# A change to a kernel

A Trainium2 kernel in raw Bass. Each change is traced through the code before it is run; then its result is given, and at the end why.

## The inputs

From the reference program:

~~~python
D_MODEL = 1024
BATCH = 1
SEQ = 256
DEPTH = 1
GRID_W = 64
HEAD_DIM = 64
N_HEADS_DIL = 8
N_HEADS_NA = 8
WIDTH_DIL = N_HEADS_DIL * HEAD_DIM
WIDTH_NA = N_HEADS_NA * HEAD_DIM
DIL_PATTERNS = ((128, 1), (512, 4), (2048, 16))
QUERY_BLOCK = 64
NA_ROWS_MAX = 8
NA_COLS = 16
T5_BUCKETS = 32
T5_MAX_DISTANCE = 1024
D_FF = 2816
CONV_WIDTH = 3
RMS_EPS = 1e-6
IN_SPLITS = (WIDTH_DIL, WIDTH_DIL, WIDTH_DIL, WIDTH_NA, WIDTH_NA, WIDTH_NA, D_MODEL, D_MODEL)
IN_COLS = sum(IN_SPLITS)
DEPTH_2 = 2
MOBA_HEADS = 8
MOBA_BLOCK = 256
MOBA_TOPK = 3
SB_HEADS = 8
MLA_HEADS = 8
MLA_Q_LORA = 256
MLA_KV_LORA = 128
MLA_NOPE = 64
MLA_ROPE = 32
MLA_V = 64
MLA_QK = MLA_NOPE + MLA_ROPE
ROPE_THETA = 500000.0
PARTIAL_ROT = HEAD_DIM // 4
Q_BLOCK = 128
N_BRANCH = 3
BRANCH_W = 512
N_SUB = 3
EPS = 1e-6
MOBA_W = MOBA_HEADS * HEAD_DIM
SB_W = SB_HEADS * HEAD_DIM
SPLIT_1 = 3 * MOBA_W
SPLIT_2 = SPLIT_1 + 3 * SB_W
SPLIT_3 = SPLIT_2 + MLA_Q_LORA
SPLIT_4 = SPLIT_3 + MLA_KV_LORA
def setup_inputs(seed=0):
    out = dict(first_inputs(seed))
    for name, value in second_inputs(seed + 1).items():
        if name != "x":
            out[name + "_2"] = value
    return out
def setup_inputs(seed=0):
    import zlib
    import numpy as np
    out = dict(_drawn_inputs(seed))
    spreads = {}
    factors = {'g_mix': 5.625, 'g_ffn': 3.05, 'conv_b': 5.983, 'mla_q_norm_2': 5.852}
    for name, (base, spread) in spreads.items():
        noise = np.random.default_rng([zlib.crc32(name.encode()), seed]).standard_normal(out[name].shape)
        drawn = base * np.exp(spread * noise) if base else spread * noise
        out[name] = __import__('jax').numpy.asarray(drawn.astype(out[name].dtype))
    for name, factor in factors.items():
        out[name] = (out[name] * factor).astype(out[name].dtype)
    return out
~~~

## The kernel

This version passes the check below. Parts that the changes do not touch are left out, as marked.

~~~python
from contextlib import ExitStack
import numpy as np
import concourse.bass as bass
from concourse import mybir
F32 = mybir.dt.float32
F32R = mybir.dt.float32r
ACT = mybir.ActivationFunctionType
ALU = mybir.AluOpType
P = 128
SEQ = 256
D = 1024
KT = D // P
HEADS = 8
HD = 64
D_FF = 2816
FT = D_FF // P
FD = FT // 2
GRID_W = 64
ROWS = SEQ // GRID_W
LAYERS = 2
# ... lines 21 to 25 left out
CH = 16 * P
RAW = 3
# ... lines 28 to 33 stand in the diff
              + [f"branch.{n}.{h}" for n in range(2) for h in range(2)])
MIX_HEAD = ["moba." + n for n in QKV[:4]]
# ... lines 36 to 49 left out
NAMES = chunk_names()
AT = {n: c for c, n in enumerate(NAMES)}
CHUNKS = len(NAMES)
# ... lines 53 to 68 left out
    at = [-1] * ADA_START
# ... lines 70 to 87 left out
    at, out = 0, {}
# ... lines 89 to 96 left out
CCOL, NCCOL = columns(("ident", P), ("ones", P), ("causal", TRI))
# ... lines 98 to 103 left out
        self.count, self.seen = 0, {}
    def up(self, *labels, n=1):
        self.count += n
        for label in labels:
            self.seen[label] = self.count
        return self.sem, n
    def at(self, label):
        return self.sem, (1 if self.known is None else self.known[label])
def program(nc, d, known):
    with ExitStack() as ctx:
        def sb(name, shape, dt=F32, scope=ctx):
            return scope.enter_context(nc.sbuf_tensor(name, shape, dt))
        raw = sb("raw", [P, RAW, CH])
        sb("weight_shift", [P, 56])
        hi = [sb(f"hi{i}", [P, CH], F32R) for i in range(SPLIT)]
        lo = [sb(f"lo{i}", [P, CH], F32R) for i in range(SPLIT)]
# ... lines 120 to 122 left out
        h_hi = sb("h_hi", [P, KT, SEQ], F32R)
        h_lo = sb("h_lo", [P, KT, SEQ], F32R)
        work_all = sb("work", [P, 4, 2 * SEQ])
        work = [work_all[:, i, :] for i in range(4)]
# ... lines 127 to 132 left out
        mod = ada_out
        gain = sb("gain", [P, 2 * 8 + LAYERS * 24])
        post_gain = sb("post_gain", [P, LAYERS * 24])
        half_b = sb("half_b", [P, LAYERS, 24])
        eps = sb("eps", [P, 1])
        total = sb("total", [P, 2, 2])
        total_of_half = sb("total_of_half", [P, 2])
        factor = sb("factor", [P, 2])
# ... lines 141 to 143 left out
        with ExitStack() as scope:
            act_hi = sb("act_hi", [P, FT, SEQ], F32R, scope)
            act_lo = sb("act_lo", [P, FT, SEQ], F32R, scope)
            flat_f = sb("flat_f", [P, KT, SEQ], F32, scope)
# ... lines 148 to 153 stand in the diff
            br_lo = sb("br_lo", [P, 12, SEQ], F32R, scope)
            gates_a = sb("gates_a", [P, 12, SEQ], F32, scope)
            with ExitStack() as inner:
                gates_b = sb("gates_b", [P, 8, SEQ], F32, inner)
            lat = sb("lat", [P, 4, SEQ], F32, scope)
            lat_sq = sb("lat_sq", [P, 3, SEQ], F32, scope)
# ... lines 160 to 165 stand in the diff
            obr_lo = sb("obr_lo", [P, 8, SEQ], F32R, scope)
            ogates = sb("ogates", [P, 16, SEQ], F32, scope)
            bcon = sb("bcon", [P, NBCOL], F32, scope)
            bias = [sb(f"bias{i}", [P, 2 * SEQ], F32, scope) for i in range(3)]
# ... lines 170 to 172 left out
        att = ctx.enter_context(nc.psum_tensor("att", [P, 4, 512], F32))
# ... lines 174 to 177 left out
        def signal(name):
            signals[name] = Signal(ctx.enter_context(nc.semaphore(name)), name, known)
            return signals[name]
        s_cond_in, s_x_in, s_par_in, s_con_in = signal("cond_in"), signal("x_in"), signal("par_in"), signal("con_in")
        s_bcon_in, s_lpar_in, s_dcon_in = signal("bcon_in"), signal("lpar_in"), signal("dcon_in")
        s_arrived = [signal(f"arrived{i}") for i in range(RAW)]
        s_ada_in = [signal(f"ada_in{i}") for i in range(ADA_START)]
        s_bias_in = [signal(f"bias_in{i}") for i in range(3)]
        s_row_out, s_row_in, s_last_in = signal("row_out"), signal("row_in"), signal("last_in")
        s_cond_b_in = signal("cond_b_in")
        s_out_stored = signal("out_stored")
        s_eps_made = signal("eps_made")
        s_mm, s_scored, s_turned, s_pv = signal("mm"), signal("scored"), signal("turned"), signal("pv")
# ... lines 191 to 196 stand in the diff
        s_lo, s_taken_v, s_ada_used, s_mods = signal("lo"), signal("taken_v"), signal("ada_used"), signal("mods")
# ... lines 198 to 204 stand in the diff
        ident = con[:, CCOL["ident"]]
        ones = con[:, CCOL["ones"]]
        def two(ap):
            return ap.rearrange("p (a t) -> p a t", a=2)
# ... lines 209 to 228 left out
        def by_token(ap):
            return ap.rearrange("p a t -> p (a t)").rearrange("p (u n) -> p u n", u=2)
        def row_of(tag):
            if tag == "out":
                return flat2(oa[:, 8:12, :])
            return flat2(ra[:, 0:4, :]) if tag[2:] == "post1" else ffn_row[:]
        turned_at = [pt[:], nps[:], att[:, 0, :], att[:, 1, :]]
        def turned_tile(t):
            return work[t // 2][:, t % 2 * SEQ:(t % 2 + 1) * SEQ]
        def across(t):
            return turned_at[t // 2][:, t % 2 * SEQ:(t % 2 + 1) * SEQ]
# ... lines 240 to 284 left out
        def _(eng):
# ... lines 286 to 306 left out
            eng.dma_start(cs[:], d["cond"][:, D:2 * D].to_broadcast([P, D])).then_inc(*s_cond_b_in.up(1, n=16))
            turned_row("down", mod[:, 40:48])
            eng.dma_start(last_row[:], d["g_final"].to_broadcast([P, D])).then_inc(*s_last_in.up("g", n=16))
# ... lines 310 to 313 left out
            eng.wait_ge(*s_last_in.at("g"))
            eng.wait_ge(*s_row_in.at("1.post2"))
        @block.tensor
        def _(eng):
            mm = nc.tensor.matmul
            def three(out, w_hi, w_lo, a_hi, a_lo, start, stop, skip=False):
                mm(out, w_hi, a_hi, start=start, stop=False, skip_group_check=skip)
                mm(out, w_hi, a_lo, start=False, stop=False, skip_group_check=skip)
                return mm(out, w_lo, a_hi, start=False, stop=stop, skip_group_check=skip)
            def free_bank(unit):
                if unit in BEFORE:
# ... lines 325 to 344 stand in the diff
                out = free_bank((c, 0))
                s = c % SPLIT
# ... lines 347 to 351 left out
                ins.then_inc(*s_mm.up((c, 0), c))
            def branch(name):
                l, _, n, half = name.split(".")
# ... lines 355 to 358 left out
                eng.wait_ge(*s_lo.at(c))
# ... lines 360 to 381 left out
            def latent_kv(name):
# ... lines 383 to 385 left out
                for part in range(4):
# ... lines 387 to 396 left out
                    ins.then_inc(*s_mm.up((c, part), *([c] if part == 3 else [])))
            def chunk(name):
# ... lines 399 to 405 left out
                elif name.split(".")[-1][0] == "v":
                    tm(name)
# ... lines 408 to 439 stand in the diff
                        eng.wait_ge(*s_h.at((l + ".merged", t // 2)))
                by_rows(l + ".out", 4, h_hi, h_lo, ready)
            def down(stage):
                def ready(t):
                    eng.wait_ge(*s_act.at((stage, t)))
                by_rows(stage, FD, act_hi, act_lo, ready)
# ... lines 446 to 463 stand in the diff
                    kind, h = heads[s]
                    if s >= 2:
# ... lines 466 to 572 left out
            def mixing(l, heads, slots, extra):
                n = len(heads)
                scored = []
                for s in range(max(n + 2, len(slots))):
# ... lines 577 to 584 left out
                    if s in extra:
                        extra[s]()
# ... lines 587 to 614 stand in the diff
                fm(f"{l}.moba.q1")
                mixing(l, MIX_HEADS, MIX_SLOTS, {
# ... lines 617 to 626 stand in the diff
            act = nc.scalar.activation
            def split(c):
                if c >= CHUNKS:
                    return
                eng.wait_ge(*s_arrived[c % RAW].at(c))
                if c >= SPLIT:
                    eng.wait_ge(*s_mm.at(c - SPLIT))
                act(hi[c % SPLIT][:], raw[:, c % RAW, :], ACT.Copy).then_inc(*s_hi.up(c))
            def log_exp():
                nc.scalar.preload_act_table_set("natural_log_exp_and_others")
            def root(tag, a, total_at, rest):
                nc.scalar.drain()
# ... lines 639 to 651 stand in the diff
                        accum_out=total[:, 1, half:half + 1])
# ... lines 653 to 692 stand in the diff
                c = AT[name]
                bank = lin[:, BANK[(c, 0)], :]
                eng.wait_ge(*s_mm.at((c, 0)))
                if kind == "gate":
# ... lines 697 to 700 left out
                    else:
                        if k == 0:
                            eng.wait_ge(*s_halved.at(l))
                        for j in range(2):
                            ins = act(out[:, j, :], bank[:, j * SEQ:(j + 1) * SEQ],
                                      ACT.Identity if k < RAW_GATES else ACT.Tanh,
                                      bias=half_b[:, int(l), 2 * k + j:2 * k + j + 1], scale=0.5)
# ... lines 708 to 794 left out
            def silu_gate(stage, k):
                c = AT[f"{stage}.{k}"]
# ... lines 797 to 803 stand in the diff
            eng.dma_start(con[:], d["con"]).then_inc(*s_con_in.up("con", n=16))
# ... lines 805 to 807 left out
            eng.wait_ge(*s_eps_made.at("eps"))
            log_exp()
            for a in range(2):
                act(att[:, 2:4, :], two(x[:, a, :]), ACT.Square, accum_out=total[:, a, 0:1])
                root("norm1", a, 0, eps[:, 0:1])
                nc.scalar.drain()
                act(by_token(work_all)[:, a, :], x[:, a, :], ACT.Identity, scale=factor[:, a:a + 1]).then_inc(
# ... lines 815 to 819 left out
            for n in ("q0", "k0"):
                take(f"o.dil.{n}")
# ... lines 822 to 830 stand in the diff
                c = AT[f"o.up.{k}"]
                eng.wait_ge(*s_mm.at((c, 0)))
# ... lines 833 to 839 left out
                act(work[2 + k % 2][:, 0:SEQ], work[k % 2][:, SEQ:2 * SEQ], ACT.Gelu_apprx_tanh).then_inc(
                    *s_gated.up(("o.up", k)))
            eng.wait_ge(*s_cond_b_in.at(1))
# ... lines 843 to 851 stand in the diff
                    silu_gate(l + ".up0", k)
# ... lines 853 to 860 stand in the diff
                    take(f"{l}.moba.{n}")
                    split(AT[f"{l}.moba.{n}"] + SPLIT)
                def square_q():
                    nc.scalar.drain()
                    act(lat_sq[:, 0:2, :], lat[:, 0:2, :], ACT.Square).then_inc(
                        *s_squared.up((l + ".lat", 0)))
                def square_kv():
                    nc.scalar.drain()
                    act(lat_sq[:, 2, :], lat[:, 2, :], ACT.Square).then_inc(
                        *s_squared.up((l + ".lat", 1)))
                def latent_r():
# ... lines 872 to 874 left out
                    nc.scalar.drain()
                    act(rs[:], rs[:], ACT.Exp, scale=-0.5).then_inc(*s_r.up(l + ".lat"))
                def latent_first():
                    eng.wait_ge(*s_lat.at(l))
                    act(lat_hi, lat[:, 0:3, :], ACT.Copy).then_inc(*s_lat_hi.up(l))
                def tanh_of(k):
                    out = gate_tiles(l, 2 * k, 2)
                    nc.scalar.drain()
# ... lines 883 to 885 left out
                }, {
# ... lines 887 to 889 left out
                    17: [lambda: tanh_of(0)], 18: [lambda: tanh_of(1)], 19: [lambda: tanh_of(2)],
# ... lines 891 to 900 stand in the diff
                    silu_gate(l + ".up2", k)
# ... lines 902 to 908 stand in the diff
            tt, ts, stt = ve.tensor_tensor, ve.tensor_scalar, ve.scalar_tensor_tensor
            ada_done = []
            def split(c):
                if c >= CHUNKS:
                    return
# ... lines 914 to 919 stand in the diff
                ve.tensor_tensor_reduce(out=w, in0=w, in1=cs[:], scale=1.0, scalar=0.0,
                                        op0=ALU.mult, op1=ALU.add,
                                        accum_out=ada_out[:, h:h + 1]).then_inc(*s_ada_used.up(h))
# ... lines 923 to 927 left out
            def shift_and_gain(tag, a, b, g, out):
                assert a + 16 <= len(ada_done)
                ve.drain()
                tt(mod[:, a:a + 16], ada_out[:, a:a + 16], b, ALU.add)
                ve.drain()
                stt(out, mod[:, a + 8:a + 16], 1.0, g, ALU.add, ALU.mult).then_inc(*s_mods.up(tag))
                ve.drain()
# ... lines 935 to 939 left out
            def layer_post(l, s):
                a = ADA_ONCE + ADA_LAYER * int(l) + 24 * s + 16
                assert a + 8 <= len(ada_done)
                ve.drain()
                tt(mod[:, a:a + 8], ada_out[:, a:a + 8], lpar[:, int(l), 24 * s + 16:24 * s + 24], ALU.add)
                ve.drain()
# ... lines 946 to 948 left out
                ve.drain()
                ts(out, out, 1.0 if s == 1 else 0.5, None, ALU.mult).then_inc(*s_mods.up(f"row {l}.post{s}"))
            def gate_of(a, tag):
                assert a + 8 <= len(ada_done)
                ve.drain()
                tt(mod[:, a:a + 8], ada_out[:, a:a + 8], par[:, PCOL["b_ada"]][:, a:a + 8], ALU.add).then_inc(
                    *s_mods.up("row " + tag))
            def modulated(tag, g):
# ... lines 957 to 1021 stand in the diff
                if s >= 2:
                    eng.wait_ge(*s_turned.at((l, s - 2)))
                for t in range(2):
                    if kind in ("dil", "na"):
                        cols, add = slice(t * SEQ, (t + 1) * SEQ), bias[s % 3]
                    else:
                        cols, add = slice(t * P, (2 * t + 1) * P), con[:, CCOL["causal"]]
                    ins = ve.tensor_tensor_reduce(out=work[s % 2][:, cols], in0=att[:, s % 2, cols], in1=add[:, cols],
                                                  scale=1.0, scalar=3e38, op0=ALU.add, op1=ALU.min,
                                                  accum_out=mn[:, s % 2, t:t + 1])
# ... lines 1032 to 1200 left out
            ve.drain()
            mixing("o", ONCE_HEADS, "dil.v0", ONCE_SLOTS, {12: [lambda: gate_of(16, "out")]})
            shift_and_gain("o.1", 24, par[:, PCOL["b_ada"]][:, 24:40], par[:, PCOL["g_ffn"]], gain[:, 8:16])
# ... lines 1204 to 1234 stand in the diff
                for k in range(FT):
                    swiglu(l + ".up0", l + ".down0", k)
# ... lines 1237 to 1248 stand in the diff
                for i, name in enumerate(("q0", "k0", "v0")):
                    split(AT[f"{l}.moba.{name}"] + SPLIT)
# ... lines 1251 to 1253 left out
                mixing(l, MIX_HEADS, "moba.q1", MIX_SLOTS, {
                    0: [lambda: rotate_moba(l, "q1")], 1: [lambda: rotate_moba(l, "k1")], 8: [lambda: layer_post(l, 1)],
                    12: [lambda: latents(l), lambda: rotate_mla_k(l), lambda: latents_second(l)],
# ... lines 1257 to 1266 stand in the diff
                    swiglu(l + ".up2", l + ".down2", k)
# ... lines 1268 to 1280 stand in the diff
    f = np.float32
    t = np.arange(SEQ)
# ... lines 1283 to 1295 left out
    count = (np.abs(rel) <= 64) * 1 + (rel % 4 == 0) * 1 + (rel % 16 == 0) * 1
# ... lines 1297 to 1304 left out
        half = n_rot // 2
# ... lines 1306 to 1320 left out
    kk, n = w.shape
    return w.reshape(kk // P, P, n // P, P).transpose(2, 1, 0, 3)
def fm_chunks(w, order=None):
# ... lines 1324 to 1427 left out
~~~

## The check

Each version is built for the chip and then run in the instruction-level simulator with its race detector on. The run must end, and the outputs must be finite and agree with the reference within bounds. A version can fail by a data race, a semaphore race, a deadlock, NaN or inf, wrong values, a read of memory that it has not written, or a refusal by the build. The simulator fills memory that was never written with NaN and refuses most reads of bytes that still belong to an earlier tile.

## Change 1, to the kernel above

~~~diff
--- before.py
+++ after.py
@@ -28,6 +28,8 @@
 SPLIT = 3
 NADA = 3
 TRI = 3 * P
+HALF = CH // 2
+BR_SHIFT = 72
 QKV = ["q0", "k0", "v0", "q1", "k1", "v1"]
 ONCE_HEAD = ["dil." + n for n in QKV[:3]]
 ONCE_SLOTS = (["dil." + n for n in QKV[3:]] + ["na." + n for n in QKV] + [f"gate.{k}" for k in range(8)]
@@ -148,6 +150,7 @@
             ffn_row = sb("ffn_row", [P, D], F32, scope)
             last_row = sb("last_row", [P, D], F32, scope)
         with ExitStack() as scope:
+            sb("br_shift", [P, BR_SHIFT], F32, scope)
             ra = sb("ra", [P, 15, SEQ], F32, scope)
             rb = sb("rb", [P, 12, SEQ], F32, scope)
             br_hi = sb("br_hi", [P, 12, SEQ], F32R, scope)
@@ -160,6 +163,7 @@
             turn = sb("turn", [P, 2, SEQ], F32, scope)
             rs, lat_hi, lat_lo = turn, br_hi[:, 8:11, :], br_lo[:, 8:11, :]
         with ExitStack() as scope:
+            sb("obr_shift", [P, BR_SHIFT], F32, scope)
             oa = sb("oa", [P, 12, SEQ], F32, scope)
             ob = sb("ob", [P, 12, SEQ], F32, scope)
             obr_hi = sb("obr_hi", [P, 8, SEQ], F32R, scope)
@@ -191,6 +195,7 @@
         s_summed, s_rotated, s_across = signal("summed"), signal("rotated"), signal("across")
         s_hi, s_taken_a, s_silu = signal("hi"), signal("taken_a"), signal("silu")
         s_squared, s_r, s_h_hi, s_part_a = signal("squared"), signal("r"), signal("h_hi"), signal("part_a")
+        s_whole = signal("whole")
         s_exped, s_pt_copied, s_logged, s_w = signal("exped"), signal("pt_copied"), signal("logged"), signal("w")
         s_o_hi, s_gated, s_conved, s_lat_hi = signal("o_hi"), signal("gated"), signal("conved"), signal("lat_hi")
         s_tanh, s_merged_hi = signal("tanh"), signal("merged_hi")
@@ -198,7 +203,7 @@
         s_maxed, s_normed, s_o_taken, s_sp, s_d = (signal("maxed"), signal("normed"), signal("o_taken"),
                                                    signal("sp"), signal("d"))
         s_part_v, s_h, s_x = signal("part_v"), signal("h"), signal("x_made")
-        s_z, s_scaled = signal("z"), signal("scaled")
+        s_z, s_scaled, s_h_hi_v = signal("z"), signal("scaled"), signal("h_hi_v")
         s_act, s_taps, s_merged, s_rot, s_lat = (signal("act_made"), signal("taps"), signal("merged"), signal("rot"),
                                                  signal("lat_made"))
         s_lat_lo, s_halved = signal("lat_lo"), signal("halved")
@@ -325,20 +330,43 @@
                     before = BEFORE[unit]
                     eng.wait_ge(*(s_taken_v if taken_by_vector(before) else s_taken_a).at(before))
                 return lin[:, BANK[unit], :]
-            def fm(name, tag=None):
+            def fm(name):
                 c = AT[name]
                 eng.wait_ge(*s_lo.at(c))
                 out = free_bank((c, 0))
                 s = c % SPLIT
-                order = ([(j, t) for j in range(2) for t in range(KT)] if tag is None else
-                         [(j, t) for t in range(KT) for j in range(2)])
-                for j, t in order:
-                    if tag is not None and j == 0:
-                        eng.wait_ge(*s_h.at((tag, t)))
-                    b = slice((j * KT + t) * P, (j * KT + t + 1) * P)
-                    ins = three(out[:, j * SEQ:(j + 1) * SEQ], hi[s][:, b], lo[s][:, b], h_hi[:, t, :], h_lo[:, t, :],
-                                t == 0 and (tag is None or j == 0), t == KT - 1, skip=tag is not None)
+                for j in range(2):
+                    for t in range(KT):
+                        b = slice((j * KT + t) * P, (j * KT + t + 1) * P)
+                        ins = three(out[:, j * SEQ:(j + 1) * SEQ], hi[s][:, b], lo[s][:, b], h_hi[:, t, :],
+                                    h_lo[:, t, :], t == 0, t == KT - 1)
                 ins.then_inc(*s_mm.up((c, 0), c))
+            def fm_first(tag, *names):
+                outs = []
+                for i, name in enumerate(names):
+                    c = AT[name]
+                    eng.wait_ge(*s_lo.at(c))
+                    out = free_bank((c, 0))
+                    outs.append(out)
+                    for t in (0, 2, 1, 3, 4, 5, 6, 7):
+                        if i == 0:
+                            eng.wait_ge(*(s_h_hi_v if t in (2, 3) else s_h_hi).at((tag, t)))
+                        for j in range(2):
+                            b = slice((j * KT + t) * P, (j * KT + t + 1) * P)
+                            o = out[:, j * SEQ:(j + 1) * SEQ]
+                            mm(o, hi[c % SPLIT][:, b], h_hi[:, t, :], start=t == 0 and j == 0, stop=False,
+                               skip_group_check=True)
+                            mm(o, lo[c % SPLIT][:, b], h_hi[:, t, :], start=False, stop=False, skip_group_check=True)
+                for i, name in enumerate(names):
+                    c = AT[name]
+                    for t in (4, 5, 6, 7, 0, 1, 2, 3):
+                        if i == 0:
+                            eng.wait_ge(*s_h.at((tag, t)))
+                        for j in range(2):
+                            b = slice((j * KT + t) * P, (j * KT + t + 1) * P)
+                            ins = mm(outs[i][:, j * SEQ:(j + 1) * SEQ], hi[c % SPLIT][:, b], h_lo[:, t, :], start=False,
+                                     stop=t == 3, skip_group_check=True)
+                    ins.then_inc(*s_mm.up((c, 0), c))
             def tm(name):
                 c = AT[name]
                 eng.wait_ge(*s_lo.at(c))
@@ -408,32 +436,35 @@
                 else:
                     fm(name)
             def by_rows(stage, count, a_hi, a_lo, ready):
-                for k in range(count):
+                def one(k, kk, a):
+                    t = 2 * k + kk
+                    s = AT[f"{stage}.{k}"] % SPLIT
+                    tokens = slice(a * P, (a + 1) * P)
+                    for i, (act, w) in enumerate(((a_hi, hi), (a_hi, lo), (a_lo, hi))):
+                        for n in range(2):
+                            ins = mm(att[:, 2 * a + n, :], act[:, t, tokens],
+                                     w[s][:, kk * D + n * 512:kk * D + (n + 1) * 512], start=t == 0 and i == 0,
+                                     stop=t == 2 * count - 1 and i == 2)
+                    return ins
+                for k in range(count - 2):
                     c = AT[f"{stage}.{k}"]
                     eng.wait_ge(*s_lo.at(c))
-                    s = c % SPLIT
-                    def one(kk, a):
-                        t = 2 * k + kk
-                        tokens = slice(a * P, (a + 1) * P)
-                        for i, (act, w) in enumerate(((a_hi, hi), (a_hi, lo), (a_lo, hi))):
-                            for n in range(2):
-                                ins = mm(att[:, 2 * a + n, :], act[:, t, tokens],
-                                         w[s][:, kk * D + n * 512:kk * D + (n + 1) * 512], start=t == 0 and i == 0,
-                                         stop=t == 2 * count - 1 and i == 2)
-                        return ins
-                    if k < count - 1:
+                    for kk in range(2):
+                        ready(2 * k + kk)
+                        for a in range(2):
+                            ins = one(k, kk, a)
+                    ins.then_inc(*s_mm.up(c))
+                for a in range(2):
+                    for k in (count - 2, count - 1):
+                        c = AT[f"{stage}.{k}"]
                         for kk in range(2):
-                            ready(2 * k + kk)
-                            for a in range(2):
-                                ins = one(kk, a)
-                        ins.then_inc(*s_mm.up(c))
-                    else:
-                        ready(2 * k)
-                        ready(2 * k + 1)
-                        for a in range(2):
-                            for kk in range(2):
-                                ins = one(kk, a)
-                            ins.then_inc(*s_mm.up((stage, a), *([c] if a else [])))
+                            if a == 0:
+                                eng.wait_ge(*s_lo.at(c))
+                                ready(2 * k + kk)
+                            ins = one(k, kk, a)
+                        if a == 1 and k == count - 2:
+                            ins.then_inc(*s_mm.up(c))
+                    ins.then_inc(*s_mm.up((stage, a), *([c] if a else [])))
             def out_proj(l):
                 def ready(t):
                     if t % 2 == 0:
@@ -446,18 +477,22 @@
             def keep_busy(n):
                 for _ in range(n):
                     mm(lin[:, 0, 0:SEQ], ones, con[:, 0:SEQ], start=True, stop=True)
-            def turn_tokens(tag, buf):
-                for a in range(2):
-                    for t in range(KT):
-                        if a == 0 and t == 0:
-                            eng.wait_ge(*(s_part_a if tag == "norm1" else s_part_v).at((tag, 0)))
-                        if a == 1 and t % 2 == 0:
-                            by = s_part_a if tag == "norm1" or t in (0, 4) else s_part_v
-                            eng.wait_ge(*by.at((tag, 1, t // 2)))
-                        ins = nc.tensor.transpose(across(t)[:, a * P:(a + 1) * P], by_token(buf)[:, a, t * P:(t + 1) * P],
-                                                  ident)
-                        if a and t % 2:
-                            ins.then_inc(*s_across.up((tag, t // 2)))
+            def turn_tokens(tag, buf, a):
+                for t in range(KT):
+                    if a == 0 and t == 0:
+                        eng.wait_ge(*(s_part_a if tag == "norm1" else s_part_v).at((tag, 0)))
+                    if a == 1 and t % 2 == 0:
+                        by = s_part_a if tag == "norm1" or t in (0, 4) else s_part_v
+                        eng.wait_ge(*by.at((tag, 1, t // 2)))
+                    ins = nc.tensor.transpose(across(t)[:, a * P:(a + 1) * P], by_token(buf)[:, a, t * P:(t + 1) * P],
+                                              ident)
+                    if a and t % 2:
+                        ins.then_inc(*s_across.up((tag, t // 2)))
+            def into_h(tag, buf, n, m):
+                keep_busy(n)
+                turn_tokens(tag, buf, 0)
+                keep_busy(m)
+                turn_tokens(tag, buf, 1)
             def scores(l, heads, *steps):
                 products = []
                 for s in steps:
@@ -587,28 +622,26 @@
                     if s < len(slots):
                         chunk(f"{l}.{slots[s]}")
             eng.wait_ge(*s_con_in.at("con"))
-            turn_tokens("norm1", work_all)
-            fm("o.dil.q0", "norm1")
+            into_h("norm1", work_all, 0, 0)
+            fm_first("norm1", "o.dil.q0")
             fm("o.dil.k0")
             tm("o.dil.v0")
             mixing("o", ONCE_HEADS, ONCE_SLOTS, {})
             out_proj("o")
-            keep_busy(8)
-            turn_tokens("norm2", oa[:, 0:8, :])
-            for k in range(FT):
-                fm(f"o.up.{k}", "norm2" if k == 0 else None)
+            into_h("norm2", oa[:, 0:8, :], 5, 4)
+            fm_first("norm2", "o.up.0", "o.up.1")
+            for k in range(2, FT):
+                fm(f"o.up.{k}")
             down("o.down")
             eng.wait_ge(*s_dcon_in.at("dcon"))
             for l in map(str, range(LAYERS)):
-                keep_busy(14 if l == "0" else 8)
-                turn_tokens(l + ".pre0", flat_f)
-                for k in range(FT):
-                    fm(f"{l}.up0.{k}", l + ".pre0" if k == 0 else None)
+                into_h(l + ".pre0", flat_f, 8 if l == "0" else 5, 8 if l == "0" else 4)
+                fm_first(l + ".pre0", f"{l}.up0.0", f"{l}.up0.1")
+                for k in range(2, FT):
+                    fm(f"{l}.up0.{k}")
                 down(l + ".down0")
-                keep_busy(8)
-                turn_tokens(l + ".pre1", flat_f)
-                fm(f"{l}.moba.q0", l + ".pre1")
-                fm(f"{l}.moba.k0")
+                into_h(l + ".pre1", flat_f, 5, 4)
+                fm_first(l + ".pre1", f"{l}.moba.q0", f"{l}.moba.k0")
                 rotary_moba(l, "q0")
                 tm(f"{l}.moba.v0")
                 rotary_moba(l, "k0")
@@ -617,10 +650,10 @@
                     0: lambda: rotary_moba(l, "q1"), 1: lambda: rotary_moba(l, "k1"), 11: lambda: latent_sums(l),
                     12: lambda: rotary_mla(l, "k"), 14: lambda: rotary_mla(l, "q")})
                 out_proj(l)
-                keep_busy(8)
-                turn_tokens(l + ".pre2", rb[:, 0:8, :])
-                for k in range(FT):
-                    fm(f"{l}.up2.{k}", l + ".pre2" if k == 0 else None)
+                into_h(l + ".pre2", rb[:, 0:8, :], 5, 4)
+                fm_first(l + ".pre2", f"{l}.up2.0", f"{l}.up2.1")
+                for k in range(2, FT):
+                    fm(f"{l}.up2.{k}")
                 down(l + ".down2")
         @block.scalar
         def _(eng):
@@ -639,13 +672,32 @@
                 act(factor[:, a:a + 1], total[:, a, total_at:total_at + 1], ACT.Ln, bias=rest, scale=1.0 / D)
                 nc.scalar.drain()
                 act(factor[:, a:a + 1], factor[:, a:a + 1], ACT.Exp, scale=-0.5).then_inc(*s_r.up((tag, a)))
+            def split_half(c, part):
+                if c >= CHUNKS:
+                    return
+                if part == 0:
+                    eng.wait_ge(*s_arrived[c % RAW].at(c))
+                    eng.wait_ge(*s_mm.at(c - SPLIT))
+                cols = slice(part * HALF, (part + 1) * HALF)
+                act(hi[c % SPLIT][:, cols], raw[:, c % RAW, cols], ACT.Copy).then_inc(
+                    *s_hi.up(c if part else (c, 0)))
             def half_done(a):
                 nc.scalar.drain()
                 act(total_of_half[:, a:a + 1], total[:, a, 0:1], ACT.Identity, bias=eps[:, 0:1], scale=1.0 / D)
-            def norm_of_x(tag, by):
-                eng.wait_ge(*s_x.at((by, 0)))
-                act(two(by_token(work_all)[:, 0, :]), two(x[:, 0, :]), ACT.Square, accum_out=total[:, 0, 0:1])
-                root(tag, 0, 0, eps[:, 0:1])
+            def factor_of_result(tag, banks, a):
+                eng.wait_ge(*s_mm.at((banks, a)))
+                act(work[2 * a], att[:, 2 * a, :], ACT.Square, accum_out=total[:, a, 0:1]).then_inc(
+                    *s_squared.up((tag, a)))
+                half_done(a)
+                eng.wait_ge(*s_z.at((tag, a)))
+                act(work[2 * a + 1], att[:, 2 * a + 1, :], ACT.Square, accum_out=total[:, a, 1:2])
+                root(tag, a, 1, total_of_half[:, a:a + 1])
+            def factor_of_x(tag, by, a):
+                if a == 0:
+                    eng.wait_ge(*s_x.at((by, 0)))
+                    act(two(by_token(work_all)[:, 0, :]), two(x[:, 0, :]), ACT.Square, accum_out=total[:, 0, 0:1])
+                    root(tag, 0, 0, eps[:, 0:1])
+                    return
                 for half in range(2):
                     eng.wait_ge(*s_x.at((by, 1, half)))
                     act(work[2 + half], x[:, 1, half * 512:(half + 1) * 512], ACT.Square,
@@ -653,40 +705,42 @@
                     if half == 0:
                         half_done(1)
                 root(tag, 1, 1, total_of_half[:, 1:2])
-            def post_norm(tag, banks):
-                for a in range(2):
-                    eng.wait_ge(*s_mm.at((banks, a)))
-                    act(work[2 * a], att[:, 2 * a, :], ACT.Square, accum_out=total[:, a, 0:1]).then_inc(
-                        *s_squared.up((tag, a)))
-                    half_done(a)
-                    eng.wait_ge(*s_z.at((tag, a)))
-                    act(work[2 * a + 1], att[:, 2 * a + 1, :], ACT.Square, accum_out=total[:, a, 1:2])
-                    root(tag, a, 1, total_of_half[:, a:a + 1])
-            def pre_norm(tag, by, buf):
-                norm_of_x(tag, by)
+            def scaled_quarters(tag, buf):
                 nc.scalar.drain()
                 for q in (0, 2):
                     part = slice(q * SEQ, (q + 1) * SEQ)
                     act(by_token(buf)[:, 1, part], x[:, 1, part], ACT.Identity, scale=factor[:, 1:2]).then_inc(
                         *s_part_a.up((tag, 1, q)))
+            def norms(post, banks, pre, buf, c):
+                normed = post[1] == "."
+                if normed:
+                    factor_of_result(post, banks, 0)
+                split_half(c, 0)
+                factor_of_x(pre, post, 0)
+                if normed:
+                    factor_of_result(post, banks, 1)
+                split_half(c, 1)
+                factor_of_x(pre, post, 1)
+                scaled_quarters(pre, buf)
             def h_first(tag, shift, mods, g):
                 eng.wait_ge(*s_mods.at(mods))
-                def whole(t):
+                def from_x(out, t):
                     eng.wait_ge(*s_across.at((tag, t // 2)))
-                    act(turned_tile(t), across(t), ACT.Identity, bias=mod[:, shift + t:shift + t + 1],
-                        scale=gain[:, g + t:g + t + 1])
-                def first(t):
-                    if t // 2 % 2 == 0:
+                    return act(out, across(t), ACT.Identity, bias=mod[:, shift + t:shift + t + 1],
+                               scale=gain[:, g + t:g + t + 1])
+                for t in (0, 1):
+                    from_x(h_hi[:, t, :], t).then_inc(*s_h_hi.up((tag, t)))
+                for t in (6, 7):
+                    from_x(turned_tile(t), t)
+                nc.scalar.drain()
+                for t in (4, 5, 6, 7):
+                    if t < 6:
                         eng.wait_ge(*s_scaled.at((tag, t)))
                     act(h_hi[:, t, :], turned_tile(t), ACT.Copy).then_inc(*s_h_hi.up((tag, t)))
-                for t in (0, 4):
-                    whole(t + 2)
-                    first(t)
-                    first(t + 1)
-                    whole(t + 3)
-                    nc.scalar.drain()
-                    first(t + 2)
-                    first(t + 3)
+                for t in (0, 1, 2, 3):
+                    if t == 2:
+                        eng.wait_ge(*s_h_hi_v.at((tag, 3)))
+                    from_x(turned_tile(t), t).then_inc(*s_whole.up((tag, t)))
             def take(name):
                 l, kind = name.split(".")[:2]
                 what = name.split(".")[-1]
@@ -797,7 +851,7 @@
                 eng.wait_ge(*s_mm.at((c, 0)))
                 act(work[2 + k % 2][:, 0:SEQ], lin[:, BANK[(c, 0)], 0:SEQ], ACT.Silu).then_inc(*s_gated.up((stage, k)))
             def down(stage):
-                for k in range(FD - 1):
+                for k in range(FD - 2):
                     split(AT[f"{stage}.{k}"] + SPLIT)
             eng.dma_start(x[:], d["x"]).then_inc(*s_x_in.up("x", n=16))
             eng.dma_start(par[:], d["par"]).then_inc(*s_par_in.up("par", n=16))
@@ -822,9 +876,9 @@
                 split(AT[f"o.dil.{n}"] + SPLIT)
             mixing("o", ONCE_HEADS, "dil.v0", ONCE_SLOTS, {}, {})
             log_exp()
-            for k in range(3):
+            for k in range(2):
                 split(AT[f"o.out.{k}"] + SPLIT)
-            pre_norm("norm2", "out", oa[:, 0:8, :])
+            norms("out", "o.out", "norm2", oa[:, 0:8, :], AT["o.up.1"])
             h_first("norm2", 24, "o.1", 8)
             split(AT["o.out.3"] + SPLIT)
             for k in range(FT):
@@ -843,9 +897,15 @@
             act(cs[:], cs[:], ACT.Silu).then_inc(*s_silu.up(1))
             log_exp()
             down("o.down")
-            norm_of_x("norm3", "down")
+            c = AT["0.up0.1"]
+            factor_of_x("norm3", "down", 0)
+            split_half(c, 0)
+            split_half(c, 1)
+            factor_of_x("0.pre0", "norm3", 0)
+            factor_of_x("norm3", "down", 1)
+            factor_of_x("0.pre0", "norm3", 1)
+            scaled_quarters("0.pre0", flat_f)
             for l in map(str, range(LAYERS)):
-                pre_norm(l + ".pre0", "norm3" if l == "0" else "0.post2", flat_f)
                 h_first(l + ".pre0", ADA_ONCE + ADA_LAYER * int(l), l + ".0", 16 + 24 * int(l))
                 split((AT["0.up0.0"] if l == "0" else AT["1.up0.0"]) - 1 + SPLIT)
                 for k in range(FT):
@@ -853,8 +913,7 @@
                     split(AT[f"{l}.up0.{k}"] + SPLIT)
                 log_exp()
                 down(l + ".down0")
-                post_norm(l + ".post0", l + ".down0")
-                pre_norm(l + ".pre1", l + ".post0", flat_f)
+                norms(l + ".post0", l + ".down0", l + ".pre1", flat_f, AT[f"{l}.moba.k0"])
                 h_first(l + ".pre1", ADA_ONCE + ADA_LAYER * int(l) + 24, l + ".1", 16 + 24 * int(l) + 8)
                 split(AT[f"{l}.down0.10"] + SPLIT)
                 for n in ("q0", "k0", "v0"):
@@ -891,10 +950,9 @@
                     20: [lambda: tanh_of(3)]})
                 tag = l + ".post1"
                 log_exp()
-                for k in range(3):
+                for k in range(2):
                     split(AT[f"{l}.out.{k}"] + SPLIT)
-                post_norm(tag, l + ".out")
-                pre_norm(l + ".pre2", tag, rb[:, 0:8, :])
+                norms(tag, l + ".out", l + ".pre2", rb[:, 0:8, :], AT[f"{l}.up2.1"])
                 h_first(l + ".pre2", ADA_ONCE + ADA_LAYER * int(l) + 48, l + ".2", 16 + 24 * int(l) + 16)
                 split(AT[f"{l}.out.3"] + SPLIT)
                 for k in range(FT):
@@ -902,7 +960,11 @@
                     split(AT[f"{l}.up2.{k}"] + SPLIT)
                 log_exp()
                 down(l + ".down2")
-                post_norm(l + ".post2", l + ".down2")
+                if l == "0":
+                    norms("0.post2", "0.down2", "1.pre0", flat_f, AT["1.up0.1"])
+                else:
+                    for a in range(2):
+                        factor_of_result("1.post2", "1.down2", a)
         @block.vector
         def _(eng):
             ve = nc.vector
@@ -914,6 +976,13 @@
                 eng.wait_ge(*s_hi.at(c))
                 tt(lo[c % SPLIT][:], raw[:, c % RAW, :], hi[c % SPLIT][:].bitcast(F32), ALU.subtract).then_inc(
                     *s_lo.up(c))
+            def split_half(c, part):
+                if c >= CHUNKS:
+                    return
+                eng.wait_ge(*s_hi.at(c if part else (c, 0)))
+                cols = slice(part * HALF, (part + 1) * HALF)
+                tt(lo[c % SPLIT][:, cols], raw[:, c % RAW, cols], hi[c % SPLIT][:, cols].bitcast(F32),
+                   ALU.subtract).then_inc(*s_lo.up(c if part else (c, 0)))
             def ada_one(h):
                 eng.wait_ge(*s_ada_in[ada_slot(h)].at(h))
                 w = ada_buffer(h)
@@ -957,65 +1026,72 @@
                 shift = {"norm1": 0, "norm2": 24}.get(tag)
                 if shift is None:
                     shift = ADA_ONCE + ADA_LAYER * int(tag[0]) + 24 * int(tag[-1])
-                def whole(t):
+                def from_x(out, t):
                     eng.wait_ge(*s_across.at((tag, t // 2)))
-                    ts(turned_tile(t), across(t), gain[:, g + t:g + t + 1], mod[:, shift + t:shift + t + 1],
-                       ALU.mult, ALU.add).then_inc(*s_scaled.up((tag, t)))
-                def rest(t):
-                    eng.wait_ge(*s_h_hi.at((tag, t)))
+                    return ts(out, across(t), gain[:, g + t:g + t + 1], mod[:, shift + t:shift + t + 1],
+                              ALU.mult, ALU.add)
+                for t in (2, 3):
+                    from_x(h_hi[:, t, :], t).then_inc(*s_h_hi_v.up((tag, t)))
+                for t in (4, 5):
+                    from_x(turned_tile(t), t).then_inc(*s_scaled.up((tag, t)))
+                for t in (4, 5, 6, 7, 0, 1, 2, 3):
+                    if t in (0, 1, 2, 3):
+                        eng.wait_ge(*s_whole.at((tag, t)))
+                    else:
+                        eng.wait_ge(*s_h_hi.at((tag, t)))
                     tt(h_lo[:, t, :], turned_tile(t), h_hi[:, t, :].bitcast(F32), ALU.subtract).then_inc(
                         *s_h.up((tag, t)))
-                whole(0)
-                whole(1)
-                rest(0)
-                rest(1)
-                whole(4)
-                whole(5)
-                for t in range(2, KT):
-                    rest(t)
-            def rest_of_stage(tag, banks, buf, normed):
+            def times(tag, banks, buf, a, n):
+                part = slice(n * 512, (n + 1) * 512)
+                normed = tag[1] == "."
+                if normed and n == 0:
+                    eng.wait_ge(*s_squared.at((tag, a)))
+                else:
+                    eng.wait_ge(*s_mm.at((banks, a)))
+                ins = tt(by_token(buf)[:, a, part], att[:, 2 * a + n, :], row_of(tag)[:, part], ALU.mult)
+                if normed and n:
+                    ins.then_inc(*s_z.up((tag, a)))
+            def plus(tag, buf, a, normed):
+                ve.drain()
+                if normed:
+                    eng.wait_ge(*s_r.at((tag, a)))
+                for half in range(1 + a):
+                    part = slice(half * 512, half * 512 + D // (1 + a))
+                    if normed:
+                        ins = stt(x[:, a, part], by_token(buf)[:, a, part], factor[:, a:a + 1], x[:, a, part], ALU.mult,
+                                  ALU.add)
+                    else:
+                        ins = tt(x[:, a, part], x[:, a, part], by_token(buf)[:, a, part], ALU.add)
+                    ins.then_inc(*s_x.up((tag, a, half) if a else (tag, a)))
+            def rest_of_stage(tag, banks, buf, c):
+                normed = tag[1] == "."
+                eng.wait_ge(*s_row_in.at(tag))
+                times(tag, banks, buf, 0, 1)
+                times(tag, banks, buf, 0, 0)
+                plus(tag, buf, 0, normed)
+                split_half(c, 0)
+                times(tag, banks, buf, 1, 1)
+                times(tag, banks, buf, 1, 0)
+            def scaled_x(tag, buf, a):
                 buf = by_token(buf)
-                def times(a, n):
-                    part = slice(n * 512, (n + 1) * 512)
-                    if normed and n == 0:
-                        eng.wait_ge(*s_squared.at((tag, a)))
-                    else:
-                        eng.wait_ge(*s_mm.at((banks, a)))
-                    ins = tt(buf[:, a, part], att[:, 2 * a + n, :], row_of(tag)[:, part], ALU.mult)
-                    if normed and n:
-                        ins.then_inc(*s_z.up((tag, a)))
-                def plus(a):
-                    ve.drain()
-                    if normed:
-                        eng.wait_ge(*s_r.at((tag, a)))
-                    for half in range(1 + a):
-                        part = slice(half * 512, half * 512 + D // (1 + a))
-                        if normed:
-                            ins = stt(x[:, a, part], buf[:, a, part], factor[:, a:a + 1], x[:, a, part], ALU.mult, ALU.add)
-                        else:
-                            ins = tt(x[:, a, part], x[:, a, part], buf[:, a, part], ALU.add)
-                        ins.then_inc(*s_x.up((tag, a, half) if a else (tag, a)))
-                eng.wait_ge(*s_row_in.at(tag))
-                times(0, 1)
-                times(0, 0)
-                if normed:
-                    times(1, 1)
-                    plus(0)
-                    times(1, 0)
-                else:
-                    plus(0)
-                    times(1, 1)
-                    times(1, 0)
-                plus(1)
-            def scaled_x(tag, buf):
-                buf = by_token(buf)
-                eng.wait_ge(*s_r.at((tag, 0)))
-                ts(buf[:, 0, :], x[:, 0, :], factor[:, 0:1], None, ALU.mult).then_inc(*s_part_v.up((tag, 0)))
-                eng.wait_ge(*s_r.at((tag, 1)))
+                eng.wait_ge(*s_r.at((tag, a)))
+                if a == 0:
+                    ts(buf[:, 0, :], x[:, 0, :], factor[:, 0:1], None, ALU.mult).then_inc(*s_part_v.up((tag, 0)))
+                    return
                 for q in (1, 3):
                     part = slice(q * SEQ, (q + 1) * SEQ)
                     ts(buf[:, 1, part], x[:, 1, part], factor[:, 1:2], None, ALU.mult).then_inc(
                         *s_part_v.up((tag, 1, q)))
+            def into_norm(post, banks, pre, buf, c):
+                rest_of_stage(post, banks, buf, c)
+                if post[1] == ".":
+                    scaled_x(pre, buf, 0)
+                    plus(post, buf, 1, True)
+                else:
+                    plus(post, buf, 1, False)
+                    scaled_x(pre, buf, 0)
+                split_half(c, 1)
+                scaled_x(pre, buf, 1)
             def largest(l, heads, s):
                 kind, h = heads[s]
                 eng.wait_ge(*s_scored.at((l, s)))
@@ -1204,31 +1280,43 @@
             eng.wait_ge(*s_lpar_in.at("lpar"))
             ts(half_b[:], lpar[:, :, LCOL["b_gate"]], 0.5, None, ALU.mult).then_inc(*s_halved.up("0", "1"))
             for k in range(3):
-                split(AT[f"o.out.{k}"] + SPLIT)
+                if k < 2:
+                    split(AT[f"o.out.{k}"] + SPLIT)
                 ada(AT[f"o.out.{k}"])
-            rest_of_stage("out", "o.out", oa[:, 0:8, :], False)
-            scaled_x("norm2", oa[:, 0:8, :])
+            into_norm("out", "o.out", "norm2", oa[:, 0:8, :], AT["o.up.1"])
             modulated("norm2", 8)
             split(AT["o.out.3"] + SPLIT)
             for k in range(FT):
                 conv_glu(k)
             gate_of(40, "down")
             for k in range(FD - 1):
-                c = AT[f"o.down.{k}"] + SPLIT
-                split(c)
+                if k < FD - 2:
+                    split(AT[f"o.down.{k}"] + SPLIT)
                 if k == 0:
                     eng.wait_ge(*s_silu.at(1))
                 ada(AT[f"o.down.{k}"])
             layer_gain("0", 0)
-            rest_of_stage("down", "o.down", flat_f, False)
-            eng.wait_ge(*s_last_in.at("g"))
-            for a in range(2):
+            c = AT["0.up0.1"]
+            def final_norm(a):
                 eng.wait_ge(*s_r.at(("norm3", a)))
                 for half in range(1 + a):
                     part = slice(half * 512, half * 512 + D // (1 + a))
                     stt(x[:, a, part], x[:, a, part], factor[:, a:a + 1], last_row[:, part], ALU.mult, ALU.mult).then_inc(
                         *s_x.up(("norm3", a, half) if a else ("norm3", a)))
-            scaled_x("0.pre0", flat_f)
+            eng.wait_ge(*s_last_in.at("g"))
+            eng.wait_ge(*s_row_in.at("down"))
+            times("down", "o.down", flat_f, 0, 1)
+            times("down", "o.down", flat_f, 0, 0)
+            plus("down", flat_f, 0, False)
+            final_norm(0)
+            times("down", "o.down", flat_f, 1, 1)
+            times("down", "o.down", flat_f, 1, 0)
+            plus("down", flat_f, 1, False)
+            split_half(c, 0)
+            scaled_x("0.pre0", flat_f, 0)
+            final_norm(1)
+            split_half(c, 1)
+            scaled_x("0.pre0", flat_f, 1)
             for l in map(str, range(LAYERS)):
                 modulated(l + ".pre0", 16 + 24 * int(l))
                 split(AT[f"{l}.up0.0"] - 1 + SPLIT)
@@ -1237,12 +1325,12 @@
                 layer_post(l, 0)
                 for k in range(FD - 1):
                     c = AT[f"{l}.down0.{k}"]
-                    split(c + SPLIT)
+                    if k < FD - 2:
+                        split(c + SPLIT)
                     ada(c)
                     if k == 4:
                         layer_gain(l, 1)
-                rest_of_stage(l + ".post0", l + ".down0", flat_f, True)
-                scaled_x(l + ".pre1", flat_f)
+                into_norm(l + ".post0", l + ".down0", l + ".pre1", flat_f, AT[f"{l}.moba.k0"])
                 modulated(l + ".pre1", 16 + 24 * int(l) + 8)
                 split(AT[f"{l}.down0.10"] + SPLIT)
                 eng.wait_ge(*s_dcon_in.at("dcon"))
@@ -1257,10 +1345,10 @@
                     14: [lambda: rotate_mla_q(l)]})
                 layer_gain(l, 2)
                 for k in range(3):
-                    split(AT[f"{l}.out.{k}"] + SPLIT)
+                    if k < 2:
+                        split(AT[f"{l}.out.{k}"] + SPLIT)
                     ada(AT[f"{l}.out.{k}"])
-                rest_of_stage(l + ".post1", l + ".out", rb[:, 0:8, :], True)
-                scaled_x(l + ".pre2", rb[:, 0:8, :])
+                into_norm(l + ".post1", l + ".out", l + ".pre2", rb[:, 0:8, :], AT[f"{l}.up2.1"])
                 modulated(l + ".pre2", 16 + 24 * int(l) + 16)
                 split(AT[f"{l}.out.3"] + SPLIT)
                 for k in range(FT):
@@ -1268,13 +1356,16 @@
                 layer_post(l, 2)
                 for k in range(FD - 1):
                     c = AT[f"{l}.down2.{k}"]
-                    split(c + SPLIT)
+                    if k < FD - 2:
+                        split(c + SPLIT)
                     ada(c)
                     if l == "0" and k == 4:
                         layer_gain("1", 0)
-                rest_of_stage(l + ".post2", l + ".down2", flat_f, True)
                 if l == "0":
-                    scaled_x("1.pre0", flat_f)
+                    into_norm("0.post2", "0.down2", "1.pre0", flat_f, AT["1.up0.1"])
+                else:
+                    rest_of_stage("1.post2", "1.down2", flat_f, CHUNKS)
+                    plus("1.post2", flat_f, 1, True)
             assert len(ada_done) == ADA_ALL
     return {n: s.seen for n, s in signals.items()}
 def constants():
~~~

### Trace

1. Hunks in order.
- `HALF` = 1024, `BR_SHIFT` = 72; unread pads `br_shift`, `obr_shift`, 288 bytes per partition each.
- New semaphores `s_whole`, `s_h_hi_v`.
- TensorE: `fm` loses `tag`; `fm_first` runs two chunks in two passes on `lin`; `by_rows` runs its last two chunks with `a` outermost; `turn_tokens` split by `a`; `into_h`.
- ScalarE: `split_half`, `factor_of_result`, `factor_of_x`, `scaled_quarters`, `norms`; `h_first` reordered; `down` splits `FD - 2` chunks.
- VectorE: `split_half`; `modulated` reordered; `times`, `plus`, `into_norm`, `final_norm`.
- Main sequences of all three engines: one `split` per stage end becomes two `split_half` calls.

2. Is every chunk still split once? `o.out.k` = c0+k, SPLIT 3. ScalarE splits c0+3 (`o.out.3`) and c0+4 (`o.up.0`), halves c0+5 (`o.up.1`), then `split(AT["o.out.3"] + SPLIT)` gives c0+6. For down, d0+k with k = 0..8 gives d0+3..d0+11; d0+12 is halved; d0+13 follows `h_first`. After `1.down2.10` both versions rely on `c >= CHUNKS`. Part 1 raises label `c` after part 0 on each engine, so `s_lo.at(c)` covers both halves. Complete.

3. Slot reuse. Part 0 waits `s_mm.at(c - SPLIT)` = `out.2` or `down.9`, chunk `count - 2`. That label now rises only at `a == 1 and k == count - 2`, and the last chunk at `(stage, 1)`. The last two chunks need `s_lo` of `out.2`, `out.3` (or `down.9`, `down.10`), all split in the shortened loops, whose own waits are on chunks of the first loop (out: c0, c0+1). No cycle. `fm_first` holds slots of two chunks until its second pass; the split after `h_first` waits on the last chunk of the previous stage, and `split(up.0 + 3)` follows `silu_gate`'s wait on `(c, 0)`. VectorE raises `s_h` in `modulated` before any of these splits.

4. Accumulation in `fm_first`. Order (0, 2, 1, ...) begins at t = 0; `start` only at t = 0, j = 0. The Trainium skill, "PSUM — Partial Sum Buffer", says the first flagged matmul clears the bits of the whole bank and later groups on disjoint columns overwrite; j = 1 uses columns 256..511. The terms hi·h_hi, lo·h_hi, hi·h_lo all appear for each t. `BANK` and `BEFORE` are left out. In `by_rows`, count is 4 or 11, so `start` at t = 0 stays in the first loop, and `stop` at t = 2·count−1 is last per bank.

5. PSUM readers in `h_first` and `modulated`. t = 0,1 lie in `pt`, 2,3 in `nps`, 4,5 in `att[:, 0]`, 6,7 in `att[:, 1]`. ScalarE alone reads `pt` and `att[:, 1]`; VectorE alone reads `att[:, 0]`. Both read `nps`: ScalarE only after `s_h_hi_v.at((tag, 3))`, which follows VectorE's two reads. ScalarE's late reads of `pt`, `nps` precede `s_whole`, then `s_h`, on which TensorE's second pass waits for every t. Waits chain without a cycle: VectorE `s_scaled` 4,5 → ScalarE `s_h_hi` 4..7 → `s_whole` 0..3 → VectorE `s_h`.

6. Does `h_lo` stay consistent? For t = 2,3 `h_hi` comes from VectorE's `ts` and the whole value from ScalarE; a last-bit difference only. VectorE's read of its own `h_hi[:, 2:4]` follows `s_whole`, which follows `s_h_hi_v` (3). A `ts` with `float32r` output: the Trainium skill does not say; VectorE already writes the F32R `h_lo` through `tt`.

7. `turned_tile` over `work_all` for "norm1": work[0..1] is token half 0, work[2..3] half 1. Writes to t = 4,5 follow `s_across` (2), which covers the transposes of half 1 up to t = 5, columns 0..767, so work[2] is read out. t = 6,7 follow (3). No overwrite of unread input.

8. Transposes of half 0 now start earlier. Does one write `att[:, 0]`, `att[:, 1]` while they are read? `s_part_v (pre, 0)` follows `s_r (pre, 0)`, after ScalarE's `factor_of_result(post, 0)`, and after VectorE's `times(0, ·)`. Banks `att[:, 2:4]` are not transpose targets. `factor_of_result(post, 1)` reads `att[:, 2]` while VectorE reads `att[:, 3]`, swapped by `s_squared` and `s_z` as for half 0.

9. Normed order, `factor[:, 0]`. Post root → `plus(0)` reads → `s_x (post, 0)` → `factor_of_x(pre, 0)` rewrites → `scaled_x(0)` after `s_r (pre, 0)`. `factor[:, 1]`: post root → `plus(1)` → `s_x (post, 1, half)` → pre root. `buf[:, 0]` is rewritten by `scaled_x` after `s_r (pre, 0)`, which follows the increment of `plus(0)`. ScalarE's `scaled_quarters` writes `buf[:, 1]` after both halves of `plus(1)` signalled. Deadlock test: VectorE `split_half(c, 0)` needs `s_hi (c, 0)`; ScalarE reaches it after `factor_of_result(0)`, needing `s_z (0)` raised by `times(0, 1)` earlier. ScalarE's `s_z (1)` comes from `times(1, 1)`, before VectorE's wait on `s_r (pre, 0)`. Closes.

10. `total[:, 0, 0]`: `half_done(0)` reads it, drains in `root` follow, then `factor_of_x(pre, 0)` writes. work[0..1] are rewritten after those drains too. work[2] in `factor_of_result(1)` and `factor_of_x(pre, 1)` is separated by `root`'s drains.

11. The "down"/"norm3" sequence. VectorE: `plus(0)` raises `("down", 0)`; ScalarE squares `x[:, 0]`, root; `final_norm(0)` writes `x[:, 0]` after `s_r ("norm3", 0)`. `plus(1)` raises `("down", 1, ·)`. ScalarE `split_half(c, 0)`, `(c, 1)` wait on `down.9` only. `factor_of_x("0.pre0", "norm3", 0)` waits `s_x ("norm3", 0)`, so `factor[:, 0]` was read. VectorE `scaled_x(0)` waits on it, then `final_norm(1)` waits `s_r ("norm3", 1)`, raised next on ScalarE, which needs only `("down", 1, ·)`. Then `("norm3", 1, ·)` feed "0.pre0". In `factor_of_x("0.pre0", ..., 1)` work[2], `total[:, 1]` follow `root`'s drains; `factor[:, 1]` is rewritten after both halves of `final_norm(1)`. `flat_f` half 0 is rewritten after a chain through `plus(0)`.

12. Shifted scopes. Moving `ra` and `oa` by 288 bytes changes which bytes alias `act_hi`, `flat_f`, `ffn_row`, `last_row`. Both mixing scopes shift equally. The loads of rows and of `bcon`, `bias`, and their waits, are left out, as are the allocations needed for a space total.

13. Last stage: `rest_of_stage("1.post2", ..., CHUNKS)` skips the split, `plus(1)` raises the same labels the store used. `times` on "out" uses `"out"[1] == "u"`, "down" gives "o": not normed, matching `norms`.

14. Weighing. No printed line gives a certain fault. The riskiest new access is ScalarE's read of `nps` beside VectorE's, closed by `eng.wait_ge(*s_h_hi_v.at((tag, 3)))`; next is the half split into a slot still feeding `by_rows`, closed by `s_mm.at(c - SPLIT)`. Remaining risk lies in unprinted aliasing, bank assignment and space. The forecast is a pass.

Verdict before the run: it passes the check (chance of passing: 66 in 100).

### Result

The version passed the check. It also gave the right result on a Trainium2 chip.

## Why change 1 passed

A near version failed with a data race:

~~~text
PsumBankConflict: PSUM bank conflict (core 0): Activation READ(att) and the earlier DVE READ(att) both use PSUM bank 2, partitions 0-31, and nothing orders them: the earlier instruction is DVE instruction #728 and engine Activation is only synchronized with DVE instructions through #723.
Prior Instruction I-17513 : DVE TensorTensor wait:S[mm]>=99 out=[dt.float32@flat_f_set:[[2048, 128], [1, 512]]] in=[dt.float32@att_set:[[2048, 128], [1, 512]], dt.float32@ffn_row_set:[[1024, 128], [1, 512]]] op=AluOpType.mult 
[cut]
~~~

From that version to this one (the hunks that bear on the fault; 2 others are left out):

~~~diff
--- before.py
+++ after.py
@@ -204,5 +204,5 @@
                                                    signal("sp"), signal("d"))
         s_part_v, s_h, s_x = signal("part_v"), signal("h"), signal("x_made")
-        s_scaled, s_h_hi_v = signal("scaled"), signal("h_hi_v")
+        s_z, s_scaled, s_h_hi_v = signal("z"), signal("scaled"), signal("h_hi_v")
         s_act, s_taps, s_merged, s_rot, s_lat = (signal("act_made"), signal("taps"), signal("merged"), signal("rot"),
                                                  signal("lat_made"))
@@ -682,9 +682,15 @@
                 act(hi[c % SPLIT][:, cols], raw[:, c % RAW, cols], ACT.Copy).then_inc(
                     *s_hi.up(c if part else (c, 0)))
+            def half_done(a):
+                nc.scalar.drain()
+                act(total_of_half[:, a:a + 1], total[:, a, 0:1], ACT.Identity, bias=eps[:, 0:1], scale=1.0 / D)
             def factor_of_result(tag, banks, a):
                 eng.wait_ge(*s_mm.at((banks, a)))
-                act(two(by_token(work_all)[:, a, :]), att[:, 2 * a:2 * a + 2, :], ACT.Square,
-                    accum_out=total[:, a, 0:1])
-                root(tag, a, 0, eps[:, 0:1])
+                act(work[2 * a], att[:, 2 * a, :], ACT.Square, accum_out=total[:, a, 0:1]).then_inc(
+                    *s_squared.up((tag, a)))
+                half_done(a)
+                eng.wait_ge(*s_z.at((tag, a)))
+                act(work[2 * a + 1], att[:, 2 * a + 1, :], ACT.Square, accum_out=total[:, a, 1:2])
+                root(tag, a, 1, total_of_half[:, a:a + 1])
             def factor_of_x(tag, by, a):
                 if a == 0:
@@ -1037,6 +1044,12 @@
             def times(tag, banks, buf, a, n):
                 part = slice(n * 512, (n + 1) * 512)
-                eng.wait_ge(*s_mm.at((banks, a)))
-                tt(by_token(buf)[:, a, part], att[:, 2 * a + n, :], row_of(tag)[:, part], ALU.mult)
+                normed = tag[1] == "."
+                if normed and n == 0:
+                    eng.wait_ge(*s_squared.at((tag, a)))
+                else:
+                    eng.wait_ge(*s_mm.at((banks, a)))
+                ins = tt(by_token(buf)[:, a, part], att[:, 2 * a + n, :], row_of(tag)[:, part], ALU.mult)
+                if normed and n:
+                    ins.then_inc(*s_z.up((tag, a)))
             def plus(tag, buf, a, normed):
                 ve.drain()
~~~

The easiest place to break is the end of a normed stage, where ScalarE (`factor_of_result`) and VectorE (`times`) both read the result banks `att[:, 2 * a]` and `att[:, 2 * a + 1]` once `s_mm.at((banks, a))` rises. The Trainium skill, "PSUM — Partial Sum Buffer", states that two engines on one bank and quadrant at once collide, reads against reads included; the message applies the same rule.

The version keeps the two engines on opposite banks. ScalarE squares bank `2 * a` and raises `s_squared`, while `times(..., a, 1)` reads bank `2 * a + 1` and raises `s_z`. Then they swap: ScalarE passes `eng.wait_ge(*s_z.at((tag, a)))`, and `times(..., a, 0)` passes `eng.wait_ge(*s_squared.at((tag, a)))`. The earlier kernel had the same handshake in `post_norm` and `rest_of_stage`; the change carried it over.

The near version squared `att[:, 2 * a:2 * a + 2, :]` in one instruction, and both engines waited on `s_mm` alone. I-17513 fits: a VectorE multiply of `att` by `ffn_row` into `flat_f`, waiting only on `S[mm]>=99`, which is `times`. The Activation read is likely that double-bank Square, likely at "0.post0", the first normed stage. The near version on a chip: not run.

The trace in hindsight. The forecast was right. Step 8 decided it, with the bank swap by `s_squared` and `s_z`; step 14 ranked the `nps` read riskier, and no run shows that fault.

Step 3 is false in "all split in the shortened loops": the loop k = 0, 1 splits c0+3 and c0+4, so `out.2` (c0+2) is split earlier, in left-out lines. Step 11 is false in "wait on `down.9` only": part 0 also waits on `s_arrived[c % RAW].at(c)`. Step 1 is false in "Main sequences of all three engines": TensorE has no `split` calls, so only ScalarE and VectorE gain `split_half`; and `fm_first` runs one chunk, not two, for "norm1".

Steps 2, 3 and 13 rested on left-out lines (chunk order, store labels). The pass settles the doubts of steps 4, 6 and 12: bank assignment, the `float32r` output of `ts`, aliasing and space.

To carry over. When a change reorders or merges ScalarE and VectorE reads of one PSUM result, check bank by bank that a semaphore runs between the two readers; a shared wait on the matmul's semaphore does not order them.
